# A change to a kernel

A Trainium2 kernel in raw Bass. Each change is traced through the code before it is run; then its result is given, and at the end why.

## The inputs

From the reference program:

~~~python
D_MODEL = 1024
BATCH = 1
SEQ = 256
DEPTH = 1
DA_HEADS = 8
DA_HEAD_DIM = 64
DA_V_DIM = 2 * DA_HEAD_DIM
DA_QK_W = DA_HEADS * 2 * DA_HEAD_DIM
DA_V_W = DA_HEADS * DA_V_DIM
Q_BLOCK = 128
DIL_PAIRS = ((128, 1), (512, 4), (2048, 16))
DIL_HEADS_PER_GROUP = 4
DIL_HEADS = DIL_HEADS_PER_GROUP * len(DIL_PAIRS)
DIL_HEAD_DIM = 64
DIL_W = DIL_HEADS * DIL_HEAD_DIM
DIL_OUT_W = DIL_HEADS_PER_GROUP * DIL_HEAD_DIM
N_BRANCH = 2
IN_COLS = 2 * DA_QK_W + DA_V_W + 3 * DIL_W + N_BRANCH * D_MODEL
ROPE_THETA = 500000.0
ROT_DIM = 16
D_FF = 2816
EPS = 1e-6
NEG = -1e30
N_META = 16
D_HY = 512
HY_GROUPS = 8
HY_SHORT = 3
HY_EMB = 33
HY_BANDS = (HY_EMB - 1) // 2
HY_FFN = 64
HY_TARGET = 1e-2
HY_DECAY_HI = 0.3
HY_DECAY_LO = 1.5
D_RG = 1024
RG_HEADS = 8
RG_HEAD_DIM = D_RG // RG_HEADS
RG_CONV = 4
RG_C = 8.0
PEER_HEADS = 8
N_KEYS = 128
N_EXPERTS = N_KEYS * N_KEYS
D_KEY = 256
D_HALF = D_KEY // 2
PEER_TOPK = 16
PEER_CHUNK = 16
D_IN = 3 * D_HY + 2 * D_RG + 2 * D_MODEL
def setup_inputs(seed=0):
    out = dict(first_inputs(seed))
    for name, value in second_inputs(seed + 1).items():
        if name != "x":
            out[name + "_2"] = value
    return out
def setup_inputs(seed=0):
    import zlib
    import numpy as np
    out = dict(_drawn_inputs(seed))
    spreads = {}
    factors = {'g_final_2': 8.287,
     'g_mix_2': 2.815,
     'b_gate_2': 7.675,
     'hy_conv_b_2': 2.895,
     'hy_b1_2': 2.889,
     'hy_freq_2': 8.0,
     'rg_gate_b_2': 27.47,
     'g_ffn_2': 30.728,
     'rg_conv_b_2': 6.03}
    for name, (base, spread) in spreads.items():
        noise = np.random.default_rng([zlib.crc32(name.encode()), seed]).standard_normal(out[name].shape)
        drawn = base * np.exp(spread * noise) if base else spread * noise
        out[name] = __import__('jax').numpy.asarray(drawn.astype(out[name].dtype))
    for name, factor in factors.items():
        out[name] = (out[name] * factor).astype(out[name].dtype)
    return out
~~~

## The kernel

This version passes the check below. Parts that the changes do not touch are left out, as marked.

~~~python
import math
from contextlib import ExitStack
import numpy as np
import concourse.bass as bass
from concourse import mybir
F32 = mybir.dt.float32
F32R = mybir.dt.float32r
I32 = mybir.dt.int32
U32 = mybir.dt.uint32
BF16 = mybir.dt.bfloat16
ALU = mybir.AluOpType
ACT = mybir.ActivationFunctionType
AX = mybir.AxisListType
P = 128
D = 1024
KT = D // P
T = 256
NM = 16
L = T + NM
FF = 2816
FT = FF // P
EPS = 1e-6
DA_H = 8
DH = 64
DIL = ((1, 64), (4, 64), (16, 64))
DIL_H = 4
# ... lines 27 to 31 left out
HYT = HY // P
HB = 16
FW = 64
RT = D // P
# ... lines 36 to 43 left out
NS = 6
NW = 3
EARLY = 4
CW = 1024
# ... lines 48 to 54 left out
START, N_CHUNKS = {}, 0
for _name, _n in STAGES:
    START[_name] = N_CHUNKS
    N_CHUNKS += _n
def _split_plan():
    by, hi, lo, before, slot = [], [], [], [], []
# ... lines 61 to 112 left out
def build(nc, x_d, meta_d, pos_d, stream_d, cols_d, w1_d, w2_d, w3_d, zt_d, decay_d, dft_d, idft_d, mask_d, sq_d, keys_d, out_d):
    with ExitStack() as ctx:
# ... lines 115 to 120 left out
        def sem(name):
            return ctx.enter_context(nc.semaphore(name))
# ... lines 123 to 125 left out
        sq = sb("sq", [P, KT, L])
        cols = sb("cols", [P, N_COLS])
        square = sb("square", [P, 3, P])
        ident, swap, ones = square[:, 0, :], square[:, 1, :], square[:, 2, :]
        stat = sb("stat", [P, 2, 32])
        rstd_out = sb("rstd_out", [P, L])
        root_t, rstd_t = stat[:, 0, 0:3], stat[:, 1, 0:3]
        sub_root_t, sub_rstd_t = stat[:, 0, 16:32], stat[:, 1, 16:32]
        small = sb("small", [P, 256])
# ... lines 135 to 140 left out
        ring_lo = over("ring_lo", "ring", 0, [P, NS, CW])
# ... lines 142 to 150 left out
        ps = ctx.enter_context(nc.psum_tensor("ps", [P, 8, 512], F32))
# ... lines 152 to 164 left out
        def col(name, n=0):
            at = COL[name] + n
            return cols[:, at:at + 1]
# ... lines 168 to 201 left out
        first = s.at
        raw, rot = s.take(2, T), s.take(2, T)
        qk = s.take(28, T)
        va, vd = s.take(2, D), s.take(2, 3 * DIL_H * DH)
# ... lines 206 to 216 left out
        ffn_act = ffn_part[:, 0, :, :], ffn_part[:, 1, :, :]
# ... lines 218 to 260 left out
        assert s.at <= TOP_AT + 42 * NK
        gates_all = arena[:, :].rearrange("p (e t) -> p e t", t=T)
# ... lines 263 to 268 stand in the diff
        lo_pool, lo_dve = sem("lo_pool"), sem("lo_dve")
        h_hi, h_lo = sem("h_hi"), sem("h_lo")
# ... lines 271 to 273 left out
        loaded_cols, loaded_square, loaded_pos = sem("loaded_cols"), sem("loaded_square"), sem("loaded_pos")
# ... lines 275 to 278 left out
        sq_ready, sq_added = sem("sq_ready"), sem("sq_added")
        ssq_ready, std_ready = sem("ssq_ready"), sem("std_ready")
        rstd_ready, rstd_spread = sem("rstd_ready"), sem("rstd_spread")
# ... lines 282 to 287 stand in the diff
        flt_pe, flt_arg, flt_sin, flt_k = sem("flt_pe"), sem("flt_arg"), sem("flt_sin"), sem("flt_k")
        lam_prod, lam_sum, lam_exp = sem("lam_prod"), sem("lam_sum"), sem("lam_exp")
# ... lines 290 to 292 left out
        qk_ready = sem("qk_ready")
        va_copied, vd_copied, gate_copied = sem("va_copied"), sem("vd_copied"), sem("gate_copied")
# ... lines 295 to 315 left out
        tok_summed, tok_std, tok_rstd = sem("tok_summed"), sem("tok_std"), sem("tok_rstd")
# ... lines 317 to 319 left out
        def acc(n):
            return ps[:, n // 2, (n % 2) * T:(n % 2 + 1) * T]
# ... lines 322 to 327 left out
        def real(buf, k):
            return buf[:, k, NM:L]
        def ffn_up(base, j):
            return base + (1 if j == 0 else 3 * j)
        def ffn_down(base, j):
            return base + (3 * FT - 1 if j == FT - 1 else 3 * j + 4)
        def hi_part(c):
            if c >= START["experts"]:
                return peer_hi[:, SLOT[c], :]
            if SLOT[c] >= 2 * NW:
# ... lines 338 to 348 stand in the diff
            return ps[:, (1, 3)[n] if n < 2 else 4 + n % 2, :]
        def squares_at(n):
            return squared if n in (0, 2, 4) else sq
# ... lines 352 to 366 left out
            return sum(1 for n in range(N_EARLY, e) if joins(n))
        def joins(e):
# ... lines 369 to 374 stand in the diff
            return ps[:, 4 + 2 * t + b, j * P:(j + 1) * P]
        def quad_bank(q):
# ... lines 377 to 379 left out
        def _(sp):
            def part(n):
# ... lines 382 to 384 left out
            part(0)
            part(1)
# ... lines 387 to 391 left out
            sp.dma_start(square[:], sq_d).then_inc(loaded_square, 16)
# ... lines 393 to 409 left out
        def _(pool):
# ... lines 411 to 443 left out
            pool.wait_ge(x_ready, 8 * 4)
# ... lines 445 to 459 left out
        def _(act_e):
# ... lines 461 to 466 left out
            act_e.dma_start(cols[:], cols_d).then_inc(loaded_cols, 16)
# ... lines 468 to 474 stand in the diff
            def sqrt_table():
                A(spare, eps_full, ACT.Sqrt)
            def gained(n, name, half):
                for k in range(KT):
                    if k == 2:
                        root(n, T, half)
                    A(h[:, k, 0:T], acc(k), ACT.Copy, scale=col(name, k)).then_inc(gy_ready, 1)
# ... lines 482 to 496 stand in the diff
                    act_e.wait_ge(chunk_done, later(BEFORE[c] + 1, i, step))
                A(hi_part(c), ring[:, c % NS, :], ACT.Copy).then_inc(hi_ready, 1)
            todo = [0]
            def hi_to(c):
                for n in range(todo[0], c + 1):
                    if BY[n]:
                        hi(n)
                todo[0] = c + 1
            def input_hi(ready, w=T):
                for k in range(KT):
                    act_e.wait_ge(h_ready, ready + k + 1)
                    A(h_parts[0][:, k, L - w:L], h[:, k, L - w:L], ACT.Copy).then_inc(h_hi, 1)
# ... lines 509 to 511 left out
            for k in range(KT):
                if k % 2 == 0:
                    act_e.wait_ge(loaded_part[k // 2], 16)
                A(h_parts[0][:, k, NM:L], real(x, k), ACT.Copy, scale=col("g_pre_ffn1", k)).then_inc(h_hi, 1)
# ... lines 516 to 526 left out
            def ffn(f, base):
# ... lines 528 to 561 left out
                with act_e.Fori(0, (FT - plain) // 2) as i:
                    for m in (plain, plain + 1):
                        turn(m, i, 2)
                todo[0] = base + 3 * FT + 2
            ffn(0, START["ffn1"])
# ... lines 567 to 584 stand in the diff
                hi_to(START["qk"] + n + 5)
                between(n)
            hi_to(START["vd"] + 4)
            act_e.wait_ge(chunk_done, START["vd"])
            act_e.wait_ge(r_kept, 2)
# ... lines 590 to 595 stand in the diff
                    act_e.wait_ge(da_mixed, 2 * (hd - 1))
                for c in range(2):
                    for q in range(2):
                        A(da_p[:, hd % 2, 2 * c + q, :], ps[:, 2 * (hd % 2) + c, q * T:(q + 1) * T], ACT.Exp,
                          bias=small[:, 64 + 8 * (hd % 2) + 2 * c + q:65 + 8 * (hd % 2) + 2 * c + q], scale=DH ** -0.5,
                          accum_out=small[:, 80 + 8 * (hd % 2) + 2 * c + q:81 + 8 * (hd % 2) + 2 * c + q]).then_inc(da_exp, 1)
            da_exps(0)
            for hd in range(DA_H):
                if hd + 1 < DA_H:
                    da_exps(hd + 1)
                hi_to(START["gates"] + hd + 3)
# ... lines 607 to 609 left out
                A(da_at[:, hd % 2, :], ps[:, 6, :], ACT.Copy).then_inc(da_tcopied, 1)
            def dl_exps(j):
                act_e.wait_ge(dl_nbias, j + 1)
                o = 98 + 10 * (j % 2)
                for q in range(2):
                    A(dl_p[j % 2][:, :, q, :], dl_p[j % 2][:, :, q, :], ACT.Exp, bias=small[:, o + 2 + q:o + 3 + q], scale=DH ** -0.5,
                      accum_out=small[:, o + 6 + q:o + 7 + q]).then_inc(dl_exp, 1)
# ... lines 617 to 639 left out
            for hd in range(DA_H):
                act_e.wait_ge(oa_ready, hd + 1)
                A(oa_parts[:, 0, hd, :], oa[:, hd, :], ACT.Copy).then_inc(oa_hi, 1)
# ... lines 643 to 647 left out
            for n in range(KT):
                hi_to(START["proj_a"] + n + 3)
                act_e.wait_ge(merged_ready, n + 1)
                A(merged_parts[:, 0, n, :], mix_bank(n), ACT.Copy).then_inc(merged_hi, 1)
            for b in range(KT // 2):
                hi_to(START["out1"] + 2 * b + 4)
                if b == KT // 2 - 1:
                    hi_to(START["ffn2"] + 3)
                    sqrt_table()
                act_e.wait_ge(chunk_done, START["out1"] + 2 * b + 2)
                squared_in(3, 2 * b, acc(2 * b))
                squared_in(3, 2 * b + 1, acc(2 * b + 1))
            gained(3, "g_post_mix", False)
            for k in range(KT):
                act_e.wait_ge(x_ready, KT + k + 1)
                scaled_hi(4, k, "g_pre_ffn2")
            hi_to(START["ffn2"] + 4)
            root(4, T)
# ... lines 666 to 679 stand in the diff
            for n in range(RT):
                if n < EARLY:
                    act_e.wait_ge(early_scaled, n + 1)
                else:
                    act_e.wait_ge(chunk_done, START["rgx"] + n + 1)
                for d in range(2):
                    A(xc[d][:, n, :], in2_bank(n)[:, 0 if d == 0 else NM:L], ACT.Identity, scale=col("rg_conv_w_2", 4 * d * RT + n), bias=col("rg_conv_b_2", d * RT + n)).then_inc(rg_tap, 1)
                hi_to(START["rgx"] + n + 5)
            for n in range(12):
                part = (2, 1, 0)[n // 4] * HYT + n % 4
                act_e.wait_ge(chunk_done, START["hyena"] + n + 1)
                A(hu[:, n, :], in2_bank(RT + n)[:, 0:L], ACT.Identity, scale=col("hy_conv_w_2", 12 + part), bias=col("hy_conv_b_2", part)).then_inc(hy_tap, 1)
                hi_to(min(START["hyena"] + n + 5, START["rggate"] - 1))
            for d in range(2):
                for g in range(2):
                    for t in range(RT):
# ... lines 696 to 701 left out
                        A(r_g[d][:, t, :] if g == 0 else gate, gate, ACT.Sigmoid, bias=col("rg_gate_b_2", n)).then_inc(rg_sig, 1)
# ... lines 703 to 810 left out
            def expert(done, buf):
                act_e.wait_ge(chunk_done, done)
                A(ge_p[:, buf, :], ps[:, 4 + buf, 0:T], ACT.Gelu_apprx_tanh).then_inc(gelu_ready, 1)
            def tokens_out(t):
                act_e.wait_ge(xt_turned, t + 1)
                for b in range(2):
                    A(x_tok[:, t, b * 512:(b + 1) * 512], ps[:, 6 + b, :], ACT.Copy).then_inc(xt_ready, 1)
# ... lines 818 to 830 left out
            def out_of(t):
                for j in range(4):
                    if j == 0:
                        act_e.wait_ge(tok_turned, 2 * t + 1)
# ... lines 835 to 849 stand in the diff
        @block.vector
        def _(dve):
            steps = [0]
            V = nc.vector
            def link(ins):
                steps[0] += 1
# ... lines 856 to 873 stand in the diff
                for k in range(1, KT):
                    add_square(n, k, w)
                    after(k)
# ... lines 877 to 880 left out
            def norm_in(n, name, src, dst, w):
# ... lines 882 to 884 left out
                for k in range(KT):
                    V.scalar_tensor_tensor(dst(k), src(k), col(name, k), rstd(w), ALU.mult, ALU.mult).then_inc(h_ready, 1)
            def residual(n):
# ... lines 888 to 899 stand in the diff
            def scaled_lo(use, k, name):
                dve.wait_ge(h_hi, use * KT + k + 1)
                V.scalar_tensor_tensor(h_parts[1][:, k, NM:L], real(x, k), col(name, k), h_parts[0][:, k, NM:L].bitcast(F32), ALU.mult, ALU.subtract).then_inc(h_lo, 1)
# ... lines 903 to 910 left out
            def input_lo(use, w=T):
                for k in range(KT):
                    dve.wait_ge(h_hi, use * KT + k + 1)
                    V.tensor_tensor(h_parts[1][:, k, L - w:L], h[:, k, L - w:L], h_parts[0][:, k, L - w:L].bitcast(F32), ALU.subtract).then_inc(h_lo, 1)
            def lo(c, i=0, his=0, los=0):
                dve.wait_ge(hi_ready, later(HI[c], i, his))
                V.tensor_tensor(ring_lo[:, c % NS, :], ring[:, c % NS, :], hi_part(c).bitcast(F32), ALU.subtract).then_inc(lo_dve, 1)
# ... lines 918 to 950 left out
            def ffn(f, base):
                def one(n, done, buf):
# ... lines 953 to 959 left out
                    V.tensor_copy(ffn_act[0][:, buf, :], up).then_inc(act_hi, 1)
                    dve.wait_ge(act_hi, n)
                    V.tensor_tensor(ffn_act[1][:, buf, :], up, ffn_act[0][:, buf, :].bitcast(F32), ALU.subtract).then_inc(act_ready, 1)
# ... lines 963 to 968 left out
                if f == 0:
                    for n in (1, 2):
                        V.tensor_tensor(small[:, n - 1:n], col(f"lambda_q{n}"), col(f"lambda_k{n}"), ALU.mult).then_inc(lam_prod, 1)
                    V.scalar_tensor_tensor(small[:, 32:48], lam, -1.0, lam, ALU.mult, ALU.max).then_inc(lam_e, 1)
# ... lines 973 to 982 left out
                with dve.Fori(0, (FT - plain) // 2) as i:
# ... lines 984 to 991 stand in the diff
            keep_rstd(2)
# ... lines 993 to 995 left out
            def between(n):
# ... lines 997 to 1013 left out
                if n == 25:
                    dve.wait_ge(lam_exp, 2)
# ... lines 1016 to 1029 left out
                    V.tensor_scalar(small[:, 160:176], pl, RG_C, None, ALU.mult).then_inc(sp_ready, 1)
                    V.tensor_scalar(small[:, 176:192], pl, -RG_C, None, ALU.mult).then_inc(sp_ready, 1)
            for n in range(28):
                dve.wait_ge(chunk_done, START["qk"] + n + 1)
                straight = qk_bank(n)[:, 0:T]
                link(V.stream_shuffle(ps[:, 6 + n % 2, 0:T], straight, HALVES))
                link(V.tensor_tensor(straight, straight, rope_c, ALU.mult))
                link(V.tensor_tensor(rot[:, n % 2, :], ps[:, 6 + n % 2, 0:T], rope_s, ALU.mult))
# ... lines 1038 to 1047 stand in the diff
            def da_max(hd):
                dve.wait_ge(da_scores, hd + 1)
                o = 8 * (hd % 2)
                link(V.tensor_reduce(small[:, 48 + o:52 + o], ps[:, 2 * (hd % 2):2 * (hd % 2) + 2, :].rearrange("p c (q k) -> p c q k", q=2), AX.X, ALU.max, negate=True))
                V.tensor_scalar(small[:, 64 + o:68 + o], small[:, 48 + o:52 + o], DH ** -0.5, None, ALU.mult).then_inc(da_nbias, 1)
            def da_mix(hd):
                dve.wait_ge(da_exp, 4 * (hd + 1))
                o = 80 + 8 * (hd % 2)
                link(V.reciprocal(small[:, o:o + 4], small[:, o:o + 4]))
                link(V.tensor_scalar(small[:, o + 2:o + 4], small[:, o + 2:o + 4], small[:, 7:8], None, ALU.mult))
                if hd >= 2:
                    dve.wait_ge(da_turned, hd - 1)
                for q in range(2):
                    link(V.tensor_scalar(da_t[:, q, :], da_p[:, hd % 2, 2 + q, :], small[:, o + 2 + q:o + 3 + q], None, ALU.mult))
                    V.scalar_tensor_tensor(da_a[:, hd % 2, q, :], da_p[:, hd % 2, q, :], small[:, o + q:o + q + 1], da_t[:, q, :], ALU.mult, ALU.add).then_inc(da_mixed, 1)
# ... lines 1063 to 1127 left out
            for n in range(KT):
                link(V.tensor_tensor(merged[:, n, :], acc(n), sg[:, 8 + n, :], ALU.mult))
# ... lines 1130 to 1136 left out
            add_squares(3)
            residual(3)
            add_squares(4, lambda k: scaled_lo(2, k - 3, "g_pre_ffn2") if k >= 3 else None)
            for k in range(KT - 3, KT):
                scaled_lo(2, k, "g_pre_ffn2")
# ... lines 1142 to 1149 stand in the diff
                    inverse(6, L)
                early_low(0, k, early_rgx, x[:, k, :], NORMS[6])
            norm_in(6, NORMS[6], lambda k: x[:, k, :], lambda k: h[:, k, :], L)
            def scale_early(n):
                dve.wait_ge(chunk_done, START["rgx"] + n + 1)
# ... lines 1155 to 1158 left out
            for n in range(RT):
# ... lines 1160 to 1162 left out
                src = in2_bank(n)
                for j in range(1, 4):
                    if j > 1:
                        dve.wait_ge(dve_step, steps[0] - 1)
                    V.scalar_tensor_tensor(xc[0][:, n, j:L], src[:, 0:L - j], col("rg_conv_w_2", j * RT + n), xc[0][:, n, j:L], ALU.mult, ALU.add).then_inc(dve_step, 1)
# ... lines 1168 to 1176 left out
            for n in range(12):
                dve.wait_ge(hy_tap, n + 1)
                src = in2_bank(RT + n)
                part = (2, 1, 0)[n // 4] * HYT + n % 4
# ... lines 1181 to 1434 left out
            def expert(tile, n, buf, part):
                dve.wait_ge(gelu_ready, n)
                V.tensor_tensor(act_p[:, buf, :], ge_p[:, buf, :], tile, ALU.mult).then_inc(act_gated, 1)
                dve.wait_ge(act_gated, n + (2 * FT - NA))
                V.tensor_copy(peer_part[0][:, part, :], act_p[:, buf, :]).then_inc(act_hi, 1)
                dve.wait_ge(act_hi, n + 2 * FT)
                V.tensor_tensor(peer_part[1][:, part, :], act_p[:, buf, :], peer_part[0][:, part, :].bitcast(F32), ALU.subtract).then_inc(peer_act, 1)
# ... lines 1442 to 1452 left out
            def add_tokens(t):
                if t == 0:
                    dve.wait_ge(xt_ready, 4)
                    dve.wait_ge(y_done, 7)
                else:
                    dve.wait_ge(chunk_done, N_CHUNKS)
                for b in range(2):
# ... lines 1460 to 1468 stand in the diff
            def out_of(t):
                dve.wait_ge(tok_turned, 2 * t + 2)
                for j in range(4):
                    V.tensor_scalar(h[:, 4 + j, NM + t * P:NM + (t + 1) * P], turned_back(t, 1, j), col(NORMS[8], 4 + j), None, ALU.mult).then_inc(out_dve, 1)
# ... lines 1473 to 1479 left out
        def _(pe):
            M = nc.tensor.matmul
            def land(c):
                pe.wait_ge(landed[c % NS], 16 * (c // NS + 1))
# ... lines 1484 to 1490 left out
            def product(out, c, cols_at, parts, start, stop):
                w_hi, w_lo = hi_part(c)[:, cols_at:cols_at + P], ring_lo[:, c % NS, cols_at:cols_at + P]
                M(out, w_hi, parts[0], start=start, stop=False, skip_group_check=True)
                M(out, w_hi, parts[1], start=False, stop=False, skip_group_check=True)
                return M(out, w_lo, parts[0], start=False, stop=stop, skip_group_check=True)
            def tile(c, out, parts, ready=None, beside=None):
                low(c)
                for k in range(KT):
                    if ready:
                        pe.wait_ge(ready[0], ready[1] + k + 1)
                    ins = product(out, c, k * P, parts(k), k == 0, k == KT - 1)
# ... lines 1502 to 1506 left out
            def h_real(k):
# ... lines 1508 to 1510 left out
            def spread(out, column, tn):
# ... lines 1512 to 1524 stand in the diff
            def warm_up(n):
                for _ in range(n):
                    M(ps[:, 6, T:T + P], ident, ident, start=True, stop=True)
            def opening(first, outs, begins, parts, hi_sem, lo_sem, seen, n=None, late=(0, 0, 0, 0), w=T, sum_at=None, spread_at=None):
                for step in range(KT + max(late)):
                    if step < KT:
                        pe.wait_ge(hi_sem, seen + step + 1)
                    for m, out in enumerate(outs):
                        c, k = first + m, step - late[m]
                        if not 0 <= k < KT:
                            continue
                        if k == 0:
                            low(c)
                        M(out, hi_part(c)[:, k * P:(k + 1) * P], parts(k)[0], start=(k == 0 and begins[m]), stop=False, skip_group_check=True)
                        M(out, ring_lo[:, c % NS, k * P:(k + 1) * P], parts(k)[0], start=False, stop=False, skip_group_check=True)
                    if step == sum_at:
                        sum_of(n, w)
                    if step == spread_at:
                        spread_rstd(n, w)
                if n is not None and sum_at is None:
                    sum_of(n, w)
                for pair in range(0, len(outs), 2):
                    for k in range(KT):
                        pe.wait_ge(lo_sem, seen + k + 1)
                        for m in (pair, pair + 1):
                            ins = M(outs[m], hi_part(first + m)[:, k * P:(k + 1) * P], parts(k)[1], start=False, stop=(k == KT - 1), skip_group_check=True)
                            if k == KT - 1:
                                ins.then_inc(chunk_done, 1)
                    if n is not None and pair == 0 and spread_at is None:
                        spread_rstd(n, w)
# ... lines 1555 to 1557 left out
            def ffn(f, base):
                def half(j, buf, part, i=0, step=0, beside=None):
                    c = ffn_up(base, j) - 1 + part
                    low(c, i, step)
                    for k in range(KT):
                        if j == 0 and part == 0:
                            pe.wait_ge(h_lo, k + 1)
# ... lines 1565 to 1568 left out
                def norm_beside(k):
                    if k == 1:
                        pe.wait_ge(loaded_square, 16)
                        sum_of(0)
                    if k == 6:
                        spread_rstd(0)
                def first(j, buf, i=0, step=0):
                    half(j, buf, 0, i, step)
                    half(j, buf, 1, i, step)
# ... lines 1578 to 1590 stand in the diff
                    pe.wait_ge(act_ready, i * 2 + (f * FT + m) if step else f * FT + m)
                    second(m - 1, (m - 1) % 2, False, False, i, step)
# ... lines 1593 to 1597 left out
                else:
                    opening(base, [ps[:, 4 + m // 2, m % 2 * T:(m % 2 + 1) * T] for m in range(4)], (True, False, True, False), h_real, h_hi, h_lo, 2 * KT, 4)
                pe.wait_ge(act_ready, f * FT + 1)
                second(0, 0, True, False)
                plain = 2
                if f == 0:
# ... lines 1604 to 1607 left out
                    M(ps[0:FW, 7, 0:L], w1[0:2 * HB + 1, :], zt[0:2 * HB + 1, :], start=True, stop=True).then_inc(flt_pe, 1)
# ... lines 1609 to 1611 left out
                    M(ps[0:FW, 7, 0:L], w2[0:FW, :], hdn[0:FW, :], start=True, stop=True).then_inc(flt_pe, 1)
# ... lines 1613 to 1615 left out
                with pe.Fori(0, (FT - plain) // 2) as i:
                    for m in (plain, plain + 1):
# ... lines 1618 to 1626 stand in the diff
                    pe.wait_ge(qk_ready, 6)
                if n in (8, 11, 14):
# ... lines 1629 to 1634 left out
                    for d in range(2):
                        ins = M(ps[0:tn, 1 + d, :], hdn[0:FW + 1, t0:t0 + tn], w3[0:FW + 1, d * HY:(d + 1) * HY], start=True, stop=True)
                    ins.then_inc(flt_pe, 1)
                if n in (17, 20, 23):
                    m = (n - 17) // 3
                    f0, fn = LT[m]
                    pe.wait_ge(flt_k, 6 + 2 * m)
                    for d, src in ((0, ksum), (1, kdif)):
# ... lines 1643 to 1657 stand in the diff
                    turned = m + 1
            pe.wait_ge(flt_k, 12)
            pe.wait_ge(qk_ready, 26)
            for name, width, b0 in (("va", D, 0), ("vd", 3 * DIL_H * DH, 4)):
                if b0:
                    pe.wait_ge(qk_ready, 28)
# ... lines 1664 to 1685 left out
                ins = tile(START["gates"] + n, gate_bank(n), h_real, None, beside)
# ... lines 1687 to 1789 left out
            opening(START["out1"], [acc(0), acc(1)], (True, False), merged_of, merged_hi, merged_lo, 0)
            for n in range(2, KT):
                tile(START["out1"] + n, acc(n), merged_of).then_inc(chunk_done, 1)
            sum_of(3)
# ... lines 1794 to 1801 stand in the diff
                if n >= 6:
                    pe.wait_ge(rg_conv, n - 5)
                tile(START["rgx"] + n, in2_bank(n)[:, 0:L], h_all, (h_lo, 3 * KT) if n == EARLY else None).then_inc(chunk_done, 1)
# ... lines 1805 to 1810 left out
            for d in range(2):
                w = L if d == 0 else T
                for g in range(2):
                    c = START["rggate"] + 2 * d + g
                    land(c)
                    for t in range(RT):
# ... lines 1817 to 1823 left out
                        M(side_bank(n)[:, 0:w], ring[:, c % NS, t * P:(t + 1) * P], xc[d][:, t, :], start=True, stop=True).then_inc(rg_gated if t < RT - 1 else chunk_done, 1)
# ... lines 1825 to 1913 left out
            def second(e, begin=False, end=False, i=0, step=0, los=0):
# ... lines 1915 to 1917 left out
                for t in range(2):
                    a_hi, a_lo = (part[:, e % 3, t * P:(t + 1) * P] for part in peer_part)
                    for b in range(2):
                        w_hi, w_lo = (part[:, b * 512:(b + 1) * 512] for part in (hi_part(c), ring_lo[:, c % NS, :]))
# ... lines 1922 to 1991 left out
def _stream(i):
# ... lines 1993 to 2002 left out
    qa, ka, va, qd, kd, vd, ga, gb = (w[:, a:b] for a, b in zip(cuts[:-1], cuts[1:]))
# ... lines 2004 to 2046 left out
def _constants():
# ... lines 2048 to 2070 left out
    sq = np.stack([np.eye(P, dtype=f32), swap, np.ones((P, P), f32)], 1)
# ... lines 2072 to 2096 left out
~~~

## The check

Each version is built for the chip and then run in the instruction-level simulator with its race detector on. The run must end, and the outputs must be finite and agree with the reference within bounds. A version can fail by a data race, a semaphore race, a deadlock, NaN or inf, wrong values, a read of memory that it has not written, or a refusal by the build. The simulator fills memory that was never written with NaN and refuses most reads of bytes that still belong to an earlier tile.

## Change 1, to the kernel above

~~~diff
--- before.py
+++ after.py
@@ -263,6 +263,9 @@
         x_tok = arena[:, 0:2 * D].rearrange("p (a d) -> p a d", a=2)
         sq_tok = sq.rearrange("p k l -> p (k l)")[:, 0:D]
         sum_t, part_t = small[:, 244:247], small[:, 247:248]
+        sums_of = small[:, 192:198].rearrange("p (a b) -> p a b", a=2)
+        y_tok = h.rearrange("p k l -> p (k l)")[:, 0:2 * D].rearrange("p (a d) -> p a d", a=2)
+        root_of = raw[:, :, 0:P]
         landed = [sem(f"landed{i}") for i in range(NS)]
         chunk_done = sem("chunk_done")
         hi_ready = sem("hi_ready")
@@ -282,6 +285,8 @@
         sub_rstd, sub_spread = sem("sub_rstd"), sem("sub_spread")
         early_hi, early_lo, early_scaled = sem("early_hi"), sem("early_lo"), sem("early_scaled")
         h_ready, x_ready = sem("h_ready"), sem("x_ready")
+        y_kept, y_kept_last, diag_ready, y_turned = sem("y_kept"), sem("y_kept_last"), sem("diag_ready"), sem("y_turned")
+        last_summed, part_ready = sem("last_summed"), sem("part_ready")
         y_done, gy_ready, r_kept, scaled, eps_set = sem("y_done"), sem("gy_ready"), sem("r_kept"), sem("scaled"), sem("eps_set")
         warm_set = sem("warm_set")
         loaded_part = [sem(f"loaded_part{n}") for n in range(KT // 2)]
@@ -338,11 +343,11 @@
                 return low_hi[:, SLOT[c] - 2 * NW, :]
             return main_hi[:, SLOT[c], :] if SLOT[c] < NW else more_hi[:, SLOT[c] - NW, :]
         def qk_bank(n):
-            return ps[:, (4, 5, 0, 1, 2, 3)[n] if n < 6 else (4, 5, 0, 3)[(n - 6) % 4], :]
+            return ps[:, (4, 5, 2, 3, 0, 1)[n] if n < 6 else (4, 5, 3, 0)[(n - 6) % 4], :]
         def mix_bank(n):
             return ps[:, 4 + n % 4, 0:T]
         def in2_bank(n):
-            return ps[:, (4, 5, 0, 1, 2, 3)[n % 6], :]
+            return ps[:, (4, 5, 2, 3, 0, 1)[n % 6], :]
         def side_bank(n):
             return ps[:, (6, 7, 4, 5)[n % 4], :]
         def wq_bank(n):
@@ -369,6 +374,10 @@
             return min(q for q in range(QUADS + 1) if up_to(q) > e)
         def late_bank(e):
             return ps[:, 2 + e % 2 if e < NA - AFTER else 4 + e % 2, :]
+        def sums_before(n):
+            return (0, 2, 3, 4, 6, 7).index(n)
+        def turned_x(k):
+            return ps[:, (6, 7, 0, 1)[k // 2], (k % 2) * T:(k % 2 + 1) * T]
         def by_token(t, b):
             return ps[:, 2 * t + b, :]
         def turned_back(t, b, j):
@@ -468,7 +477,7 @@
             def squared_in(n, k, src, w=T):
                 A(squares_at(n)[:, k, 0:w] if k else running(n, w), src, ACT.Square).then_inc(sq_ready, 1)
             def root(n, w, half=False):
-                act_e.wait_ge(ssq_ready, n + 1)
+                act_e.wait_ge(ssq_ready, sums_before(n) + 1)
                 for p, c in token_tiles(w):
                     ins = A(root_t[0:p, c], ps[0:p, 6, c], ACT.Sqrt, scale=(4.0 if half else 1.0) / D, bias=(eps_half if half else eps_full)[0:p, :])
                 ins.then_inc(std_ready, 1)
@@ -482,15 +491,15 @@
             def scaled_hi(n, k, name):
                 A(h_parts[0][:, k, NM:L], real(x, k), ACT.Copy, scale=col(name, k)).then_inc(h_hi, 1)
                 squared_in(n, k, real(x, k))
-            def down_squares(n, f, base):
-                for b in range(KT // 2):
-                    if b < KT // 2 - 1:
-                        act_e.wait_ge(y_done, 3 * f + b + 1)
-                    else:
-                        hi_to(base + 3 * FT + 3)
-                        act_e.wait_ge(chunk_done, base + 3 * FT)
-                    squared_in(n, 2 * b, acc(2 * b))
-                    squared_in(n, 2 * b + 1, acc(2 * b + 1))
+            def token_roots(f, base):
+                for n, (t, b) in enumerate(((0, 0), (0, 1), (1, 0))):
+                    act_e.wait_ge(y_kept, 3 * f + n + 1)
+                    A(sq_tok[:, 0:512], y_tok[:, t, b * 512:(b + 1) * 512], ACT.Square, accum_out=sums_of[:, t, b:b + 1]).then_inc(tok_summed, 1)
+                    if n:
+                        act_e.wait_ge(tok_summed, 3 * f + n + 1)
+                        act_e.wait_ge(part_ready, 2 * f + t + 1)
+                        A(root_t[:, t:t + 1], sums_of[:, t, 1 - t:2 - t], ACT.Sqrt, scale=4.0 / D, bias=sums_of[:, t, 2:3]).then_inc(tok_std, 1)
+                A(y_tok[:, 1, 512:1024], by_token(1, 1), ACT.Copy).then_inc(y_kept_last, 1)
             def hi(c, i=0, step=0):
                 act_e.wait_ge(landed[c % NS], later(16 * (c // NS + 1), i, step // NS * 16))
                 if BEFORE[c] is not None:
@@ -567,18 +576,18 @@
             act_e.dma_start(mask, mask_d).then_inc(loaded_mask, 16)
             sqrt_table()
             hi_to(START["qk"] + 2)
-            down_squares(1, 0, START["ffn1"])
-            gained(1, "g_post_ffn1", True)
-            hi_to(START["qk"] + 4)
+            token_roots(0, START["ffn1"])
+            hi_to(START["qk"] + 3)
             for k in range(KT):
                 act_e.wait_ge(x_ready, k + 1)
                 scaled_hi(2, k, "g_pre_mix")
+            hi_to(START["qk"] + 4)
             root(2, T)
             hi_to(START["qk"] + 5)
             def between(n):
                 if n == 0:
                     act_e.wait_ge(lam_sum, 1)
-                    A(small[:, 4:6], ps[:, 3, 0:2], ACT.Exp).then_inc(lam_exp, 1)
+                    A(small[:, 4:6], ps[:, 1, 0:2], ACT.Exp).then_inc(lam_exp, 1)
                     act_e.wait_ge(lam_e, 1)
                     A(small[:, 16:32], small[:, 32:48], ACT.Exp, scale=-1.0).then_inc(lam_exp, 1)
             for n in range(28):
@@ -590,6 +599,10 @@
             for b in range(4):
                 A(va[:, b // 2, (b % 2) * 512:(b % 2 + 1) * 512], ps[:, b, :], ACT.Copy, scale=rstd_t[:, b // 2:b // 2 + 1]).then_inc(va_copied, 1)
             hi_to(START["gates"] + 2)
+            act_e.wait_ge(chunk_done, START["gates"])
+            for b in range(4):
+                c0, cn = (b % 2) * 512, (512, 256)[b % 2]
+                A(vd[:, b // 2, c0:c0 + cn], ps[:, 4 + b, 0:cn], ACT.Copy, scale=rstd_t[:, b // 2:b // 2 + 1]).then_inc(vd_copied, 1)
             def da_exps(hd):
                 act_e.wait_ge(da_nbias, hd + 1)
                 if hd >= 2:
@@ -666,14 +679,14 @@
             ffn(1, START["ffn2"])
             sqrt_table()
             hi_to(START["rgx"] + 2)
-            down_squares(5, 1, START["ffn2"])
-            gained(5, "g_post_ffn2", True)
-            hi_to(START["rgx"] + 4)
+            token_roots(1, START["ffn2"])
+            hi_to(START["rgx"] + 3)
             act_e.wait_ge(loaded_small, 16 * N_SMALL)
             for k in range(KT):
                 act_e.wait_ge(x_ready, 2 * KT + k + 1)
                 A(early_rgx[0][:, k, :], x[:, k, :], ACT.Copy, scale=col(NORMS[6], k)).then_inc(early_hi, 1)
                 squared_in(6, k, x[:, k, :], L)
+            hi_to(START["rgx"] + 4)
             root(6, L)
             hi_to(START["rgx"] + 5)
             input_hi(0, L)
@@ -835,15 +848,15 @@
                     A(h[:, j, NM + t * P:NM + (t + 1) * P], turned_back(t, 0, j), ACT.Copy, scale=col(NORMS[8], j)).then_inc(out_act, 1)
             act_e.wait_ge(xt_added, 2)
             A(sq_tok, x_tok[:, 0, :], ACT.Square, accum_out=sum_t[:, 0:1]).then_inc(tok_summed, 1)
-            act_e.wait_ge(tok_summed, 1)
+            act_e.wait_ge(tok_summed, 7)
             A(root_t[:, 0:1], sum_t[:, 0:1], ACT.Sqrt, scale=1.0 / D, bias=eps_full).then_inc(tok_std, 1)
             act_e.wait_ge(xt_added, 3)
             A(sq_tok[:, 0:512], x_tok[:, 1, 0:512], ACT.Square, accum_out=sum_t[:, 1:2]).then_inc(tok_summed, 1)
-            act_e.wait_ge(tok_summed, 2)
+            act_e.wait_ge(tok_summed, 8)
             A(part_t, sum_t[:, 1:2], ACT.Identity, scale=1.0 / D, bias=eps_full).then_inc(tok_summed, 1)
             act_e.wait_ge(xt_added, 4)
             A(sq_tok[:, 512:1024], x_tok[:, 1, 512:1024], ACT.Square, accum_out=sum_t[:, 2:3]).then_inc(tok_summed, 1)
-            act_e.wait_ge(tok_summed, 4)
+            act_e.wait_ge(tok_summed, 10)
             A(root_t[:, 1:2], sum_t[:, 2:3], ACT.Sqrt, scale=1.0 / D, bias=part_t).then_inc(tok_std, 1)
             out_of(0)
             out_of(1)
@@ -856,18 +869,18 @@
                 ins.then_inc(dve_step, 1)
                 dve.wait_ge(dve_step, steps[0])
             def inverse(n, w):
-                dve.wait_ge(std_ready, n + 1)
+                dve.wait_ge(std_ready, sums_before(n) + 1)
                 for p, c in token_tiles(w):
                     ins = V.reciprocal(rstd_t[0:p, c], root_t[0:p, c])
                 ins.then_inc(rstd_ready, 1)
             def inverse_root(n, w):
                 if n != 6:
                     inverse(n, w)
-                dve.wait_ge(rstd_spread, n + 1)
+                dve.wait_ge(rstd_spread, sums_before(n) + 1)
             def add_square(n, k, w=T):
-                dve.wait_ge(sq_ready, KT * n + k + 1)
+                dve.wait_ge(sq_ready, KT * sums_before(n) + k + 1)
                 if k > 1:
-                    dve.wait_ge(sq_added, (KT - 1) * n + k - 1)
+                    dve.wait_ge(sq_added, (KT - 1) * sums_before(n) + k - 1)
                 total = running(n, w)
                 V.tensor_tensor(total if k < KT - 1 else squares_at(n)[:, 0, 0:w], total, squares_at(n)[:, k, 0:w], ALU.add).then_inc(sq_added, 1)
             def add_squares(n, after=lambda k: None, w=T):
@@ -888,12 +901,32 @@
                 inverse_root(n, T)
                 for k in range(KT + 1):
                     if k < KT:
-                        dve.wait_ge(gy_ready, n // 2 * KT + (k | 1) + 1)
+                        dve.wait_ge(gy_ready, (k | 1) + 1)
                         V.tensor_tensor(acc(k), h[:, k, 0:T], rstd(T), ALU.mult).then_inc(dve_step, 1)
                         steps[0] += 1
                     if k:
                         dve.wait_ge(dve_step, steps[0] - (k < KT))
                         V.tensor_tensor(real(x, k - 1), real(x, k - 1), acc(k - 1), ALU.add).then_inc(x_ready, 1)
+            def root_diagonal(f, t):
+                dve.wait_ge(tok_std, 2 * f + t + 1)
+                V.reciprocal(rstd_t[:, t:t + 1], root_t[:, t:t + 1]).then_inc(tok_rstd, 1)
+                dve.wait_ge(tok_rstd, 2 * f + t + 1)
+                V.tensor_scalar(root_of[:, t, :], ident, rstd_t[:, t:t + 1], None, ALU.mult).then_inc(diag_ready, 1)
+            def residual_by_token(f, base, name):
+                for n, (t, b) in enumerate(((0, 0), (0, 1), (1, 0))):
+                    dve.wait_ge(y_done, 3 * f + n + 1)
+                    V.tensor_copy(y_tok[:, t, b * 512:(b + 1) * 512], by_token(t, b)).then_inc(y_kept, 1)
+                dve.wait_ge(tok_summed, 3 * f + 1)
+                V.tensor_scalar(sums_of[:, 0, 2:3], sums_of[:, 0, 0:1], 4.0 / D, 4.0 * EPS, ALU.mult, ALU.add).then_inc(part_ready, 1)
+                dve.wait_ge(chunk_done, base + 3 * FT)
+                V.scalar_tensor_tensor(sq_tok[:, 512:1024], by_token(1, 1), 1.0, by_token(1, 1), ALU.mult, ALU.mult, accum_out=sums_of[:, 1, 1:2]).then_inc(last_summed, 1)
+                dve.wait_ge(last_summed, f + 1)
+                V.tensor_scalar(sums_of[:, 1, 2:3], sums_of[:, 1, 1:2], 4.0 / D, 4.0 * EPS, ALU.mult, ALU.add).then_inc(part_ready, 1)
+                root_diagonal(f, 0)
+                root_diagonal(f, 1)
+                for k in range(KT):
+                    dve.wait_ge(y_turned, KT * f + k + 1)
+                    V.scalar_tensor_tensor(real(x, k), turned_x(k), col(name, k), real(x, k), ALU.mult, ALU.add).then_inc(x_ready, 1)
             def early_low(seen, k, parts, src, name):
                 dve.wait_ge(early_hi, seen + k + 1)
                 V.scalar_tensor_tensor(parts[1][:, k, :], src, col(name, k), parts[0][:, k, :].bitcast(F32), ALU.mult, ALU.subtract).then_inc(early_lo, 1)
@@ -984,8 +1017,8 @@
                     for m in (plain, plain + 1):
                         turn_of(m, i, 2)
             ffn(0, START["ffn1"])
-            add_squares(1)
-            residual(1)
+            dve.wait_ge(loaded_square, 16)
+            residual_by_token(0, START["ffn1"], "g_post_ffn1")
             add_squares(2, lambda k: scaled_lo(1, k - 3, "g_pre_mix") if k >= 3 else None)
             for k in range(KT - 3, KT):
                 scaled_lo(1, k, "g_pre_mix")
@@ -1038,10 +1071,6 @@
                 V.tensor_tensor(qk[:, n, :], rot[:, n % 2, :], straight, ALU.add).then_inc(qk_ready, 1)
                 dve.wait_ge(qk_ready, n + 1)
                 between(n)
-            dve.wait_ge(chunk_done, START["gates"])
-            for b in range(4):
-                c0, cn = (b % 2) * 512, (512, 256)[b % 2]
-                V.tensor_scalar(vd[:, b // 2, c0:c0 + cn], ps[:, 4 + b, 0:cn], rstd_t[:, b // 2:b // 2 + 1], None, ALU.mult).then_inc(vd_copied, 1)
             def gate_scale(n):
                 dve.wait_ge(chunk_done, START["gates"] + n + 1)
                 V.tensor_tensor(sg[:, n, :], gate_bank(n), rstd_out[:, 0:T], ALU.mult).then_inc(gate_copied, 1)
@@ -1142,8 +1171,7 @@
             lo(START["ffn2"] + 4)
             keep_rstd(4)
             ffn(1, START["ffn2"])
-            add_squares(5)
-            residual(5)
+            residual_by_token(1, START["ffn2"], "g_post_ffn2")
             add_squares(6, w=L)
             for k in range(KT):
                 if k == KT // 2:
@@ -1460,9 +1488,9 @@
                     piece = x_tok[:, t, b * 512:(b + 1) * 512]
                     V.tensor_tensor(piece, piece, by_token(t, b), ALU.add).then_inc(xt_added, 1)
             def scale_tokens(t):
-                dve.wait_ge(tok_std, t + 1)
+                dve.wait_ge(tok_std, 4 + t + 1)
                 V.reciprocal(rstd_t[:, t:t + 1], root_t[:, t:t + 1]).then_inc(tok_rstd, 1)
-                dve.wait_ge(tok_rstd, t + 1)
+                dve.wait_ge(tok_rstd, 4 + t + 1)
                 for b in range(2):
                     piece = x_tok[:, t, b * 512:(b + 1) * 512]
                     V.tensor_scalar(piece, piece, rstd_t[:, t:t + 1], None, ALU.mult).then_inc(tok_scaled, 1)
@@ -1512,13 +1540,13 @@
                 return M(out, column.to_broadcast([tn, P]), ident[0:tn, 0:tn], start=True, stop=True)
             def sum_of(n, w=T):
                 if n:
-                    pe.wait_ge(std_ready, n)
-                pe.wait_ge(sq_added, (KT - 1) * (n + 1))
+                    pe.wait_ge(std_ready, sums_before(n))
+                pe.wait_ge(sq_added, (KT - 1) * (sums_before(n) + 1))
                 for t, (t0, tn) in enumerate(LT[0:2] if w == T else LT):
                     ins = M(ps[0:tn, 6, t:t + 1], squares_at(n)[:, 0, t0:t0 + tn], ones[:, 0:1], start=(t == 0), stop=True, skip_group_check=True)
                 ins.then_inc(ssq_ready, 1)
             def spread_rstd(n, w=T):
-                pe.wait_ge(rstd_ready, n + 1)
+                pe.wait_ge(rstd_ready, sums_before(n) + 1)
                 for t, (t0, tn) in enumerate(LT[0:2] if w == T else LT):
                     ins = spread(ps[:, 7, t0:t0 + tn], rstd_t[0:tn, t:t + 1], tn)
                 ins.then_inc(rstd_spread, 1)
@@ -1578,13 +1606,16 @@
                 def second(j, buf, begin, end, i=0, step=0):
                     c = ffn_down(base, j)
                     low(c, i, step)
-                    for t in range(KT):
-                        ins = product(acc(t), c, t * P, (ffn_act[0][:, buf, :], ffn_act[1][:, buf, :]), begin and t % 2 == 0, end)
-                        if end and t % 2 and t < KT - 1:
-                            ins.then_inc(y_done, 1)
+                    for t in range(2):
+                        a_hi, a_lo = (part[:, buf, t * P:(t + 1) * P] for part in ffn_act)
+                        for b in range(2):
+                            w_hi, w_lo = (part[:, b * 512:(b + 1) * 512] for part in (hi_part(c), ring_lo[:, c % NS, :]))
+                            M(by_token(t, b), a_hi, w_hi, start=begin, stop=False)
+                            M(by_token(t, b), a_hi, w_lo, start=False, stop=False)
+                            ins = M(by_token(t, b), a_lo, w_hi, start=False, stop=end)
+                            if end and t + b < 2:
+                                ins.then_inc(y_done, 1)
                     ins.then_inc(chunk_done, 1)
-                    if end:
-                        sum_of(4 * f + 1)
                 def turn(m, i=0, step=0):
                     pe.wait_ge(act_ready, i * 2 + (f * FT + m - 1) if step else f * FT + m - 1)
                     first(m, m % 2, i, 2 * step)
@@ -1618,9 +1649,18 @@
                         turn(m, i, 2)
                 pe.wait_ge(act_ready, f * FT + FT)
                 second(FT - 1, (FT - 1) % 2, False, True)
+            def turn_back(f):
+                for t in range(2):
+                    pe.wait_ge(y_kept, 3 * f + 2 + t)
+                    pe.wait_ge(diag_ready, 2 * f + t + 1)
+                    for k in range(KT):
+                        if t and k == KT // 2:
+                            pe.wait_ge(y_kept_last, f + 1)
+                        ins = M(turned_x(k)[:, t * P:(t + 1) * P], y_tok[:, t, k * P:(k + 1) * P], root_of[:, t, :], start=True, stop=True)
+                        if t:
+                            ins.then_inc(y_turned, 1)
             ffn(0, START["ffn1"])
-            spread_rstd(1)
-            warm_up(6)
+            turn_back(0)
             def between(n):
                 if n == 8:
                     pe.wait_ge(iota_ready, 1)
@@ -1643,15 +1683,15 @@
                         for k, (t0, tn) in enumerate(LT):
                             ins = M(ps[0:fn, 1 + d, :], dft[0:tn, k, d, f0:f0 + fn], src[0:tn, k, :], start=(k == 0), stop=(k == 2))
                     ins.then_inc(flt_pe, 1)
-            opening(START["qk"], [qk_bank(m)[:, 0:T] for m in range(4)], (True,) * 4, h_real, h_hi, h_lo, KT, 2, (0, 0, 2, 4))
+            opening(START["qk"], [qk_bank(m)[:, 0:T] for m in range(4)], (True,) * 4, h_real, h_hi, h_lo, KT, 2, (0, 0, 0, 2))
             pe.wait_ge(lam_prod, 2)
-            M(ps[:, 3, 0:2], ones, small[:, 0:2], start=True, stop=True).then_inc(lam_sum, 1)
+            M(ps[:, 1, 0:2], ones, small[:, 0:2], start=True, stop=True).then_inc(lam_sum, 1)
             turned = 0
             for n in range(4, 28):
                 if n == 5:
                     pe.wait_ge(lam_exp, 1)
                 elif n > 5:
-                    pe.wait_ge(qk_ready, n - 5 if n < 9 else n - 3)
+                    pe.wait_ge(qk_ready, n - 5 if n < 8 else n - 4 if n == 8 else n - 3)
                 tile(START["qk"] + n, qk_bank(n)[:, 0:T], h_real).then_inc(chunk_done, 1)
                 for m in range(turned, min(turned + 2, n)):
                     between(m + 1)
@@ -1794,8 +1834,7 @@
             spread_rstd(3)
             warm_up(6)
             ffn(1, START["ffn2"])
-            spread_rstd(5)
-            warm_up(6)
+            turn_back(1)
             opening(START["rgx"], [in2_bank(m)[:, 0:L] for m in range(4)], (True,) * 4, lambda k: (early_rgx[0][:, k, :], early_rgx[1][:, k, :]),
                     early_hi, early_lo, 0, 6, (0, 0, KT, KT), L, KT + 1, KT + 6)
             for n in range(4, RT):
~~~

### Trace

1. Hunks in order.
   - Names: `sums_of` = small 192:198, `y_tok` over `h`, `root_of` over `raw`, six new semaphores.
   - `qk_bank` and `in2_bank` are permuted. `sums_before` and `turned_x` (banks 6, 7, 0, 1, two halves each) are added.
   - `root`, `inverse`, `add_square`, `sum_of` and `spread_rstd` count by `sums_before`.
   - ACT: `token_roots` replaces `down_squares` and `gained` for both ffns. The lambda Exp reads bank 1. The `vd` copies move from DVE to ACT. Final `tok_summed` waits become 7, 8, 10.
   - DVE: `root_diagonal` and `residual_by_token` are added. `residual` waits `(k | 1) + 1`. Final `tok_std` and `tok_rstd` waits gain 4.
   - PE: the ffn down product goes by token into banks 0..3. `turn_back` replaces spread and warm-up. The lambda sum uses bank 1, a late tuple changes, and the wait for tile 8 becomes n - 4.

2. Norm counters. The remaining norms are 0, 2, 3, 4, 6, 7, with indices 0..5. For n=2, `sum_of` waits `std_ready` 1 and `sq_added` 14, and `root` waits `ssq_ready` 2. For n=6 the values are 4, 35 and 5. `gained` now runs only for norm 3, so `gy_ready` 2, 2, 4, 4, ..., 8, 8 matches its eight increments. These counts close.

3. Token counters. `tok_summed` rises by 3 per ffn, so 6 precede the tail and its waits become 7, 8, 10. `tok_std` and `tok_rstd` rise by 2 per ffn, so the tail needs 5 and 6, which `4 + t + 1` gives. `y_done` gains (0,0), (0,1), (1,0) per ffn, so the later wait for 7 still has 6 before it.

4. Down product. The old form used weight columns as the stationary operand. The new one uses `ffn_act` columns t*128 as stationary and 512 weight columns as moving, so each output is one whole 2 KiB bank. With `begin`, each of the four banks gets one `start=True`, with no second group in the bank whose bits could be cleared.

5. Arithmetic. For t=0, part = sums[0,0]*4/D + 4*EPS and Sqrt takes sums[0,1]*4/D + part. For t=1 the roles swap. The reciprocal is half the inverse root mean square, as intended. `y_tok.T @ diag` yields channels by tokens, and `col(name, k)` then scales per channel. The formula is right.

6. Do ACT and DVE meet in bank 3? DVE squares `by_token(1, 1)`, waits `last_summed`, then raises `part_ready` to 2f+2. ACT waits exactly that before its Sqrt and the later Copy of bank 3. The two reads are ordered.

7. Is that DVE square legal? `V.scalar_tensor_tensor(sq_tok[:, 512:1024], by_token(1, 1), 1.0, by_token(1, 1), ...)` has two tensor inputs in PSUM. The Trainium skill's PSUM page allows a VectorE instruction one; with two, the second reads as zeros and no error is reported. On the chip sums[1,1] would be 0 and the scale of tokens 128..255 wrong. Whether the builder refuses it, or the simulator models the zeros, is not shown. This is a real hardware fault whose form in the check is uncertain.

8. `y_tok` and diagonal order. PE at t=0 waits `y_kept` 3f+2 and `diag_ready` 2f+1. At t=1 it waits 3f+3 and 2f+2, and before k=4 also `y_kept_last` f+1. Columns 512..1023 of token tile 1 are therefore written before k=4 reads them. Banks 0 and 1 are overwritten at t=0 only after the DVE copies counted by `y_kept` 2. What else shares the bytes of `raw` during ffn2 stands in left-out lines.

9. `sq_tok[:, 0:512]` is written by ACT at n=0 and again at n=1, with no completion wait between. The second wait is `y_kept`, which does not depend on ACT. The skill describes ACT as strict FIFO, and nobody reads these bytes. No certain fault follows here.

10. Reading back. PE at t=1 runs k=0..7 and does `ins.then_inc(y_turned, 1)` after each. DVE runs `dve.wait_ge(y_turned, KT * f + k + 1)` and then reads `turned_x(k)`.
    - f=0, k=0: DVE passes at 1 and reads bank 6, columns 0..255. PE's next instruction is k=1, writing `turned_x(1)[:, 128:256]`, which is bank 6, columns 384..511. Does any wait hold PE? Between k=0 and k=1 there is none.
    - k=2: value 3 admits a read of bank 7, while k=3 writes bank 7, columns 384..511.
    - k=4: value 5 admits bank 0, and k=5 writes its other half. PE may already be past it, since DVE takes time, but nothing requires that.
    - k=6: bank 1 is read while k=7 may write it.
    - k=7: the last increment has come and the read is safe.

    For k=0 DVE has finished its diagonal work and is normally waiting, because `y_turned` 1 needs `diag_ready` 2f+2. The read and the k=1 matmul then start together.

11. Does disjointness of columns save it? The PSUM page says a TensorE write and a VectorE read in one bank and quadrant at once raise a collision, disjoint columns included, and that order must be kept by bank. Both accesses cover all 128 partitions. The old `residual` respects this with `(k | 1) + 1`, which waits for both halves of a bank; the new wait does not round up. This leads to a bank conflict.

12. qk banks. Tile 6 reuses bank 4 after `qk_ready` 1, and tile 7 bank 5 after 2. Tile 8 takes bank 3, last held by tile 3, after 4. Tile 9 takes bank 0 from tile 4 after 6, and tile 10 takes bank 4 from tile 6 after 7. Tile 5 writes bank 1 after `lam_exp` 1, which is past the ACT read. Filter banks 1 and 2 have the visible `pe.wait_ge(qk_ready, 6)`, which covers tiles 2 and 5. Opening tiles need all `h_hi` before they end. The lambda product in bank 1 follows them, by which time DVE has read `turned_x(7)`. These close.

13. Moved `vd` copies. ACT waits `chunk_done` START["gates"] and reads banks 4..7 with the same scale. The `vd_copied` count stays at four. Its consumers are in left-out lines.

14. Weighing. The unguarded half-bank read of step 10 occurs in both ffns, first at k=0 of ffn1, where timing makes the overlap near certain. The doubled PSUM operand of step 7 comes earlier in program order, but the printed rule makes it silent, and a refusal by the build is only possible. The forecast is a PSUM bank conflict between PE writing `turned_x(1)` and DVE reading `turned_x(0)` in bank 6, with a build refusal over the two PSUM inputs as the main alternative.

Verdict before the run: it fails with a data race (chance of passing: 12 in 100).

### Result

The version was refused by the build.

~~~text
AssertionError: scalar_tensor_tensor: in0 and in1 cannot both be in PSUM; an instruction reads at most one non-scalar input from PSUM (copy one to SBUF first)
  line 2132, in kernel: build(nc, *args, out)
  line 863, in build: @block.vector
  line 1021, in _: residual_by_token(0, START["ffn1"], "g_post_ffn1")
  line 922, in residual_by_token: V.scalar_tensor_tensor(sq_tok[:, 512:1024], by_token(1, 1), 1.0, by_token(1, 1), ALU.mult, ALU.mult, accum_out=sums_of[:, 1, 1:2]).then_inc(last_summed, 1)
~~~

## Trying a fix

Step 7 found this fault: `in0` and `in1` of the message are the two `by_token(1, 1)` operands in `residual_by_token`, both PSUM bank 3. One must come from SBUF. No other printed vector line pairs PSUM tensors. The patch also closes step 10's half-bank read.

~~~diff
--- before.py
+++ after.py
@@ -920,5 +920,6 @@
                 V.tensor_scalar(sums_of[:, 0, 2:3], sums_of[:, 0, 0:1], 4.0 / D, 4.0 * EPS, ALU.mult, ALU.add).then_inc(part_ready, 1)
                 dve.wait_ge(chunk_done, base + 3 * FT)
-                V.scalar_tensor_tensor(sq_tok[:, 512:1024], by_token(1, 1), 1.0, by_token(1, 1), ALU.mult, ALU.mult, accum_out=sums_of[:, 1, 1:2]).then_inc(last_summed, 1)
+                link(V.tensor_copy(sq_tok[:, 512:1024], by_token(1, 1)))
+                V.scalar_tensor_tensor(sq_tok[:, 512:1024], by_token(1, 1), 1.0, sq_tok[:, 512:1024], ALU.mult, ALU.mult, accum_out=sums_of[:, 1, 1:2]).then_inc(last_summed, 1)
                 dve.wait_ge(last_summed, f + 1)
                 V.tensor_scalar(sums_of[:, 1, 2:3], sums_of[:, 1, 1:2], 4.0 / D, 4.0 * EPS, ALU.mult, ALU.add).then_inc(part_ready, 1)
@@ -926,5 +927,5 @@
                 root_diagonal(f, 1)
                 for k in range(KT):
-                    dve.wait_ge(y_turned, KT * f + k + 1)
+                    dve.wait_ge(y_turned, KT * f + (k | 1) + 1)
                     V.scalar_tensor_tensor(real(x, k), turned_x(k), col(name, k), real(x, k), ALU.mult, ALU.add).then_inc(x_ready, 1)
             def early_low(seen, k, parts, src, name):
~~~

The product now has one PSUM input, and `link` waits for the copy before it is read. The bytes are the scratch the square already wrote, and `dve_step` and `steps[0]` rise together. The `y_turned` wait reaches at most KT * f + 8, which PE supplies without needing DVE again, so it cannot deadlock. Remaining risk lies in left-out users of `raw`, `small` 192:198 and the moved `vd` copies, which the refusal may have hidden. Chance of passing: 74 in 100.

The patched version failed with a data race.

~~~text
RaceCondition: Single-core race (core 0)
WRITE(sq) without proper synchronization with prior op WRITE(sq) which is Activation instruction #126, but this WRITE is only synchronized with Activation instructions through #122.
Prior Instruction I-975 : ACT Activation wait:S[y_kept]>=1 out=[dt.float32@sq_set:[[2176, 128], [1, 512]], dt.float32@small_set+192:[[256, 128], [1, 1]]] in=[dt.float32@h_set:[[2176, 128], [1, 512]], 0, 1, 0] func=ActivationFunctionType.Square  update:S[tok_summed]++1
Current Instruction I-977 : ACT Activation wait:S[y_kept]>=2 out=[dt.float32@sq_set:[[2176, 128], [1, 512]], dt.float32@small_set+193:[[256, 128], [1, 1]]] in=[dt.float32@h_set+512:[[2176, 128], [1, 512]], 0, 1, 0] func=ActivationFunctionType.Square  update:S[tok_summed]++1
~~~

### A second try, on top of the first

The first fault is gone: the build took the copied operand, and another fault that the refusal hid now shows. The message names I-975, waiting `y_kept` 1 and writing `sq_set` 512 columns with its sum at small 192, and I-977, waiting `y_kept` 2 with its sum at small 193. They are n = 0 and n = 1 of `token_roots(0, ...)`, both writing `sq_tok[:, 0:512]`. `y_kept` comes from DVE copies that await PE only, so it does not report I-975 complete, and the wait for `tok_summed` 3f+2 comes after the second write. The change set this off by reusing the scratch. The repair can await `tok_summed` 3f+1 before n = 1. Turn n = 2 is already covered by 3f+2. For n = 1, columns 512:1024 would not do, since DVE squares there. The tail already waits between its squares.

~~~diff
--- before.py
+++ after.py
@@ -495,4 +495,6 @@
                 for n, (t, b) in enumerate(((0, 0), (0, 1), (1, 0))):
                     act_e.wait_ge(y_kept, 3 * f + n + 1)
+                    if n:
+                        act_e.wait_ge(tok_summed, 3 * f + n)
                     A(sq_tok[:, 0:512], y_tok[:, t, b * 512:(b + 1) * 512], ACT.Square, accum_out=sums_of[:, t, b:b + 1]).then_inc(tok_summed, 1)
                     if n:
~~~

For n = 1 the wait is for 3f+1, supplied by the n = 0 square already issued, so the overlap closes without a deadlock. No count changes, and the tail still starts from six. In ffn2 the n = 0 write follows the `tok_summed` 3 wait and the DVE reads of norm 3. Later faults may still be hidden, in the sharing of `raw` and small 192:198 or in consumers of the moved `vd` copies. Chance of passing: 77 in 100.

The patched version passed the check.

The run confirms both cures for the check; the patched version was not run on a chip. The bank 3 square keeps one PSUM input, and ACT's squares of `sq_tok[:, 0:512]` no longer overlap. No printed line reads what those squares write there, so the added wait gives the order that the check demands and changes no value in the printed code. At n = 2 the added wait is already met by the earlier one for 3f+2. The `(k | 1)` wait gives up reading an even k while PE does the next; no run tested it alone.

## Why change 1 failed

The deciding rule is that one VectorE instruction (`max_index` and `match_replace` aside) reads at most one tensor input from PSUM, and the same tile read twice is no exception. The builder asserts it, and the Trainium skill's page on PSUM gives the same limit. Before the change `down_squares` squared each `acc` on ACT with one input, so no vector instruction here read two.

The runs showed a second fault. Queue order on ACT did not count as completion for two writes to the same bytes: the second needs a wait that proves the first complete, or an explicit drain. In the removed `down_squares`, `squared_in` wrote `squares_at(n)[:, k, 0:w]`, or `running(n, w)` for k = 0, a place of its own for each k, so its back-to-back squares needed no such wait.

On a chip. The build refuses this version, so no program exists and nothing reaches a chip.

The trace in hindsight. Step 7 found the illegal instruction and quoted the rule, but left "Whether the builder refuses it" open. Step 14 then ranked it under the bank conflict because the rule "makes it silent". A builder's refusal precedes every simulated access, and the operands are fixed by the printed `by_token`, so a refusal by the build was the better forecast.

Step 9 closed two writes to `sq_tok[:, 0:512]` on ACT's FIFO and on nobody reading the bytes. The run after the first try reported exactly these writes as a race. FIFO orders the queue, but the check wants the earlier write complete before the later one, even when the data is scratch.

Steps 10 and 11 found that DVE could read one half of a bank while PE wrote the other. The first try mended this wait together with the operand. The rule it rests on makes it a real hazard, but whether the check would report it is not shown. The patched version awaits both halves of the bank.

To carry over. When a change adds a VectorE instruction with two tensor inputs (`max_index` and `match_replace` aside), resolve each to its memory; if both are PSUM, even the same tile, forecast the build's refusal ahead of any race. Then check that each rewrite of scratch bytes by ACT or DVE is ordered, by its own wait, an earlier one or an explicit drain, after the earlier write's completion, on the same engine too.
